# Weight staging in idle activation slots, an earlier and reordered start-up, and priority for the rstd step on Pool, in a two-layer hybrid block kernel

A Trainium2 kernel in Tile, reviewed for correctness before it was run.

## The reference

~~~python
import jax, jax.numpy as jnp
from jax import lax
import numpy as np
D_MODEL = 1024
BATCH = 1
SEQ = 512
DEPTH = 2
N_HEADS_ATTN = 8
HEAD_DIM = 64
ATTN_WIDTH = N_HEADS_ATTN * HEAD_DIM
ROPE_DIM = HEAD_DIM // 4
ROPE_THETA = 500000.0
IDX_HEADS = 8
IDX_DIM = 64
IDX_ROPE_DIM = IDX_DIM // 4
INDEX_TOPK = 256
Q_BLOCK = 64
LRU_WIDTH = 512
LRU_BLOCKS = 8
LRU_BLOCK_DIM = LRU_WIDTH // LRU_BLOCKS
CONV_WIDTH = 4
LRU_C = 8.0
GMLP_WIDTH = 512
GMLP_GROUPS = 8
GMLP_GROUP_DIM = GMLP_WIDTH // GMLP_GROUPS
CHUNK = 128
N_BRANCH = 3
BRANCH_WIDTH = 512
FFN_DIM = 4 * D_MODEL
PLE_DIM = 256
EPS = 1e-6
IN_SPLITS = (ATTN_WIDTH, ATTN_WIDTH, ATTN_WIDTH, IDX_HEADS * IDX_DIM, IDX_DIM, IDX_HEADS,
             LRU_WIDTH, LRU_WIDTH, GMLP_WIDTH, GMLP_WIDTH, N_BRANCH * D_MODEL)
IN_WIDTH = sum(IN_SPLITS)
kernel_name = 'hybrid_dsa_rglru_gmlp_block'
def rms_norm(x, g):
    xf = x.astype(jnp.float32)
    y = xf * lax.rsqrt(jnp.mean(xf * xf, axis=-1, keepdims=True) + EPS)
    return (y * g.astype(jnp.float32)).astype(x.dtype)
def apply_partial_rope(x, positions, rot_dim):
    half = rot_dim // 2
    inv_freq = ROPE_THETA ** (-jnp.arange(half, dtype=jnp.float32) * 2.0 / rot_dim)
    ang = positions.astype(jnp.float32)[..., None] * inv_freq
    cos = jnp.cos(ang)[:, :, None, :].astype(x.dtype)
    sin = jnp.sin(ang)[:, :, None, :].astype(x.dtype)
    x1 = x[..., :half]
    x2 = x[..., half:rot_dim]
    return jnp.concatenate([x1 * cos - x2 * sin, x2 * cos + x1 * sin, x[..., rot_dim:]], axis=-1)
def dsa_attention(q, k, v, qi, ki, wi):
    B, L = q.shape[0], q.shape[1]
    top_k = min(INDEX_TOPK, L // 4)
    nb = L // Q_BLOCK
    key_pos = jnp.arange(L)
    attn_scale = HEAD_DIM ** -0.5
    idx_scale = (IDX_DIM ** -0.5) * (IDX_HEADS ** -0.5)
    ki32 = ki.astype(jnp.float32)
    def to_blocks(a):
        return jnp.moveaxis(a.reshape((B, nb, Q_BLOCK) + a.shape[2:]), 1, 0)
    def one_block(args):
        qb, qib, wib, qpos = args
        dots = jnp.einsum('bqhd,bsd->bqhs', qib.astype(jnp.float32), ki32)
        score = jnp.einsum('bqh,bqhs->bqs', wib.astype(jnp.float32), jax.nn.relu(dots)) * idx_scale
        causal = key_pos[None, :] <= qpos[:, None]
        score = jnp.where(causal[None], score, -jnp.inf)
        _, sel = lax.top_k(score, top_k)
        valid = sel <= qpos[None, :, None]
        kg = jax.vmap(lambda kb, ib: kb[ib])(k, sel)
        vg = jax.vmap(lambda vb, ib: vb[ib])(v, sel)
        logits = jnp.einsum('bqhd,bqkhd->bqhk', qb, kg).astype(jnp.float32) * attn_scale
        logits = jnp.where(valid[:, :, None, :], logits, -jnp.inf)
        prob = jax.nn.softmax(logits, axis=-1).astype(v.dtype)
        return jnp.einsum('bqhk,bqkhd->bqhd', prob, vg)
    qpos_blocks = jnp.arange(L).reshape(nb, Q_BLOCK)
    out = lax.map(one_block, (to_blocks(q), to_blocks(qi), to_blocks(wi), qpos_blocks))
    return jnp.moveaxis(out, 0, 1).reshape(B, L, ATTN_WIDTH)
def causal_depthwise_conv(x, w, b):
    C = x.shape[-1]
    y = lax.conv_general_dilated(x, w.astype(x.dtype)[:, None, :], window_strides=(1,),
                                 padding=((CONV_WIDTH - 1, 0),),
                                 dimension_numbers=('NWC', 'WIO', 'NWC'),
                                 feature_group_count=C)
    return y + b.astype(x.dtype)
def rg_lru(x, w_a, b_a, w_x, b_x, lam):
    B, L, _ = x.shape
    xb = x.reshape(B, L, LRU_BLOCKS, LRU_BLOCK_DIM)
    r = jax.nn.sigmoid(jnp.einsum('bshi,hij->bshj', xb, w_a).reshape(B, L, LRU_WIDTH) + b_a)
    i = jax.nn.sigmoid(jnp.einsum('bshi,hij->bshj', xb, w_x).reshape(B, L, LRU_WIDTH) + b_x)
    log_a = -LRU_C * r.astype(jnp.float32) * jax.nn.softplus(-lam.astype(jnp.float32))
    a = jnp.exp(log_a)
    inp = jnp.sqrt(-jnp.expm1(2.0 * log_a)) * (i * x).astype(jnp.float32)
    def combine(left, right):
        a1, b1 = left
        a2, b2 = right
        return a1 * a2, a2 * b1 + b2
    _, h = lax.associative_scan(combine, (a, inp), axis=1)
    return h.astype(x.dtype)
def chunked_spatial_gating(u, v, w_s, b_s):
    B, L, _ = u.shape
    nc = L // CHUNK
    vg = v.reshape(B, nc, CHUNK, GMLP_GROUPS, GMLP_GROUP_DIM)
    mask = jnp.tril(jnp.ones((CHUNK, CHUNK), dtype=bool))
    w = jnp.where(mask[None], w_s, 0).astype(v.dtype)
    mixed = jnp.einsum('gts,bcsgd->bctgd', w, vg) + jnp.transpose(b_s).astype(v.dtype)[:, :, None]
    return u * mixed.reshape(B, L, GMLP_WIDTH)
def hybrid_layer(x, p_i, positions, g_pre_mix, w_in, conv_w, conv_b, w_rg_a, b_rg_a, w_rg_x, b_rg_x,
                 lru_lambda, g_gmlp_v, w_spatial, b_spatial, w_branch, w_out, g_post_mix,
                 g_pre_ffn, w_ffn_up, w_ffn_down, g_post_ffn, w_ple, w_ple_gate, g_post_ple):
    B, L, D = x.shape
    h = rms_norm(x, g_pre_mix)
    proj = h @ w_in
    offsets = [int(o) for o in np.cumsum(IN_SPLITS)[:-1]]
    q, k, v, qi, ki, wi, xr, gr, zu, zv, gate_logits = jnp.split(proj, offsets, axis=-1)
    q = apply_partial_rope(q.reshape(B, L, N_HEADS_ATTN, HEAD_DIM), positions, ROPE_DIM)
    k = apply_partial_rope(k.reshape(B, L, N_HEADS_ATTN, HEAD_DIM), positions, ROPE_DIM)
    v = v.reshape(B, L, N_HEADS_ATTN, HEAD_DIM)
    qi = apply_partial_rope(qi.reshape(B, L, IDX_HEADS, IDX_DIM), positions, IDX_ROPE_DIM)
    ki = apply_partial_rope(ki[:, :, None, :], positions, IDX_ROPE_DIM)[:, :, 0, :]
    y_a = dsa_attention(q, k, v, qi, ki, wi)
    xr = causal_depthwise_conv(xr, conv_w, conv_b)
    y_b = rg_lru(xr, w_rg_a, b_rg_a, w_rg_x, b_rg_x, lru_lambda) * jax.nn.gelu(gr)
    y_c = chunked_spatial_gating(jax.nn.gelu(zu), rms_norm(jax.nn.gelu(zv), g_gmlp_v), w_spatial, b_spatial)
    ys = jnp.stack([y_a, y_b, y_c], axis=0)
    branch = jnp.einsum('nbsw,nwd->nbsd', ys, w_branch)
    gates = jax.nn.sigmoid(gate_logits.reshape(B, L, N_BRANCH, D))
    merged = jnp.einsum('bsnd,nbsd->bsd', gates, branch)
    x = x + rms_norm(merged @ w_out, g_post_mix)
    h2 = rms_norm(x, g_pre_ffn)
    f = jnp.square(jax.nn.relu(h2 @ w_ffn_up)) @ w_ffn_down
    x = x + rms_norm(f, g_post_ffn)
    ple = (p_i.astype(x.dtype) @ w_ple) * jax.nn.sigmoid(x @ w_ple_gate)
    return x + rms_norm(ple, g_post_ple)
def setup_inputs(seed: int = 0) -> dict:
    key = jax.random.key(seed)
    ks = jax.random.split(key, 32)
    f32 = jnp.float32
    def nrm(k, shape, fan_in):
        return jax.random.normal(k, shape, f32) * (fan_in ** -0.5)
    def gain(k, n):
        return 1.0 + 0.05 * jax.random.normal(k, (DEPTH, n), f32)
    u = jax.random.uniform(ks[10], (DEPTH, LRU_WIDTH), f32, 0.9, 0.999)
    base = u ** (1.0 / LRU_C)
    lru_lambda = jnp.log(base) - jnp.log1p(-base)
    return {
        'x': jax.random.normal(ks[0], (BATCH, SEQ, D_MODEL), f32),
        'p': jax.random.normal(ks[1], (DEPTH, BATCH, SEQ, PLE_DIM), f32),
        'positions': jnp.broadcast_to(jnp.arange(SEQ, dtype=jnp.int32), (BATCH, SEQ)),
        'g_pre_mix': gain(ks[2], D_MODEL),
        'w_in': nrm(ks[3], (DEPTH, D_MODEL, IN_WIDTH), D_MODEL),
        'conv_w': nrm(ks[4], (DEPTH, CONV_WIDTH, LRU_WIDTH), CONV_WIDTH),
        'conv_b': 0.01 * jax.random.normal(ks[5], (DEPTH, LRU_WIDTH), f32),
        'w_rg_a': nrm(ks[6], (DEPTH, LRU_BLOCKS, LRU_BLOCK_DIM, LRU_BLOCK_DIM), LRU_BLOCK_DIM),
        'b_rg_a': 0.01 * jax.random.normal(ks[7], (DEPTH, LRU_WIDTH), f32),
        'w_rg_x': nrm(ks[8], (DEPTH, LRU_BLOCKS, LRU_BLOCK_DIM, LRU_BLOCK_DIM), LRU_BLOCK_DIM),
        'b_rg_x': 0.01 * jax.random.normal(ks[9], (DEPTH, LRU_WIDTH), f32),
        'lru_lambda': lru_lambda,
        'g_gmlp_v': gain(ks[11], GMLP_WIDTH),
        'w_spatial': nrm(ks[12], (DEPTH, GMLP_GROUPS, CHUNK, CHUNK), CHUNK),
        'b_spatial': 1.0 + 0.1 * jax.random.normal(ks[13], (DEPTH, GMLP_GROUPS, CHUNK), f32),
        'w_branch': nrm(ks[14], (DEPTH, N_BRANCH, BRANCH_WIDTH, D_MODEL), BRANCH_WIDTH),
        'w_out': nrm(ks[15], (DEPTH, D_MODEL, D_MODEL), D_MODEL),
        'g_post_mix': gain(ks[16], D_MODEL),
        'g_pre_ffn': gain(ks[17], D_MODEL),
        'w_ffn_up': nrm(ks[18], (DEPTH, D_MODEL, FFN_DIM), D_MODEL),
        'w_ffn_down': nrm(ks[19], (DEPTH, FFN_DIM, D_MODEL), FFN_DIM),
        'g_post_ffn': gain(ks[20], D_MODEL),
        'w_ple': nrm(ks[21], (DEPTH, PLE_DIM, D_MODEL), PLE_DIM),
        'w_ple_gate': nrm(ks[22], (DEPTH, D_MODEL, D_MODEL), D_MODEL),
        'g_post_ple': gain(ks[23], D_MODEL),
    }
def reference(x, p, positions, g_pre_mix, w_in, conv_w, conv_b, w_rg_a, b_rg_a, w_rg_x, b_rg_x,
              lru_lambda, g_gmlp_v, w_spatial, b_spatial, w_branch, w_out, g_post_mix,
              g_pre_ffn, w_ffn_up, w_ffn_down, g_post_ffn, w_ple, w_ple_gate, g_post_ple):
    for i in range(DEPTH):
        x = hybrid_layer(x, p[i], positions, g_pre_mix[i], w_in[i], conv_w[i], conv_b[i],
                         w_rg_a[i], b_rg_a[i], w_rg_x[i], b_rg_x[i], lru_lambda[i], g_gmlp_v[i],
                         w_spatial[i], b_spatial[i], w_branch[i], w_out[i], g_post_mix[i],
                         g_pre_ffn[i], w_ffn_up[i], w_ffn_down[i], g_post_ffn[i],
                         w_ple[i], w_ple_gate[i], g_post_ple[i])
    return x
_drawn_inputs = setup_inputs
def setup_inputs(seed=0):
    import zlib
    import numpy as np
    out = dict(_drawn_inputs(seed))
    spreads = {}
    factors = {'b_rg_a': 64.0, 'b_rg_x': 47.956, 'g_gmlp_v': 2.892, 'conv_b': 2.887}
    for name, (base, spread) in spreads.items():
        noise = np.random.default_rng([zlib.crc32(name.encode()), seed]).standard_normal(out[name].shape)
        drawn = base * np.exp(spread * noise) if base else spread * noise
        out[name] = __import__('jax').numpy.asarray(drawn.astype(out[name].dtype))
    for name, factor in factors.items():
        out[name] = (out[name] * factor).astype(out[name].dtype)
    return out
~~~

## The kernel before

This version passed the check below.

Parts that the change does not touch are left out, as marked.

~~~python
from contextlib import contextmanager
import concourse.bass as bass
import concourse.tile as tile
from concourse import mybir
from concourse._compat import with_exitstack
from concourse.masks import make_identity
F32 = mybir.dt.float32
F32R = mybir.dt.float32r
BF16 = mybir.dt.bfloat16
I32 = mybir.dt.int32
AF = mybir.ActivationFunctionType
ALU = mybir.AluOpType
PSUM = bass.MemoryType.PSUM
DEPTH = 2
S = 512
D = 1024
KT = 8
TOPK = 128
EPS = 1e-6
NEG = -1.0e30
IDX_SCALE = (64 ** -0.5) * (8 ** -0.5)
ATT_SCALE = 64 ** -0.5
TILES = (
# ... lines 24 to 32 left out
TILE_AT = {n: i for i, n in enumerate(TILES)}
V_PRE, V_POST, V_FFN, V_PFFN, V_PPLE = 0, 8, 16, 24, 32
V_CW, V_CB, V_BA, V_BX, V_LAM, V_GV = 40, 56, 60, 64, 68, 72
NVEC = 76
# ... lines 37 to 39 left out
def hybrid_block_kernel(ctx, tc, xT, pT, pos, vec, bsp, freq, w_in, w_tok, w_lru, w_sp, w_br, w_out, w_up, w_dn, w_ple, w_gate, out, depth=DEPTH, dbg=None):
    nc = tc.nc
    V, A, G, PE = nc.vector, nc.scalar, nc.gpsimd, nc.tensor
    cp = ctx.enter_context(tc.tile_pool(name="cp", bufs=1))
    wp = ctx.enter_context(tc.tile_pool(name="wp", bufs=1))
    tp = ctx.enter_context(tc.tile_pool(name="tp", bufs=1))
    ep = ctx.enter_context(tc.tile_pool(name="ep", bufs=1))
    pp = ctx.enter_context(tc.tile_pool(name="pp", bufs=1, space=PSUM))
    uid = [0]
    def nm(p):
        uid[0] += 1
        return f"{p}_{uid[0]}"
    def tmp(dt=F32):
        return tp.tile([128, S], dt, tag="tmp", name=nm("tmp"), bufs=NTMP)
    def small(n, tag="sm", bufs=8):
        return cp.tile([128, n], F32, tag=tag, name=nm(tag), bufs=bufs)
    def bank():
        return pp.tile([128, 512], F32, tag="ps", name=nm("ps"), bufs=8)
    def slot(tag, dt=F32, big=False):
        return cp.tile([128, 4, S] if big else [128, S], dt, tag=tag, name=nm(tag))
    NTMP = 11
    FULL = slice(0, S)
    HALVES = (slice(0, S // 2), slice(S // 2, S))
    def width(r):
        return r.stop - r.start
    NWB = 4
    LAG = 1
    TAIL = 3
    LEAD = 256
    ATT = 13
    TURN = 7
    PICK = 1.7
    WARM = 70
    FIRST = [0, 1, 4]
    for n, tag, bufs in ((4, "sm", 8), (4, "rt", 4), (32, "wi", 2), (8, "m8", 4), (1, "cnt", 4), (4, "sp8", 2), (4, "nsp8", 2), (2, "mx", 8), (8, "gp", 2)):
        small(n, tag, bufs)
    vecs = [(ep if l else cp).tile([128, NVEC], F32, tag=f"vec{l}", name=f"vec{l}") for l in range(depth)]
    ident = ep.tile([128, 128], F32, tag="ident", name="ident")
    make_identity(nc, ident)
    warm = small(1)
    V.memset(warm, 0.0)
    A.activation(warm, warm, AF.Square)
    ones2 = ep.tile([128, 2], F32, tag="ones2", name="ones2")
    V.memset(ones2, 1.0)
    mhalf = ep.tile([128, 4], F32, tag="mhalf", name="mhalf")
    V.memset(mhalf, -0.5)
    BIAS = [ep.tile([128, 128 * (t + 1)], BF16, tag=f"bias{t}", name=f"bias{t}") for t in range(4)]
    V.memset(BIAS[3], 1.0)
    wps = bank()
    for _ in range(WARM):
        PE.matmul(wps[:, 0:64], BIAS[3][:, 0:128], BIAS[3][:, 0:64], start=True, stop=True)
    tri = BIAS[0]
    G.memset(tri, 0.0)
    G.affine_select(out=tri, in_=tri, compare_op=ALU.is_ge, fill=NEG, base=0, pattern=[[-1, 128]], channel_multiplier=1)
    fq = ep.tile([128, 8], F32, tag="fq", name="fq")
    posi = ep.tile([128, 4], I32, tag="posi", name="posi")
    cp.tile([128, LEAD // 4], F32, tag="lead", name="lead")
    X = [cp.tile([128, S], F32, tag=f"X{k}", name=f"X{k}") for k in range(KT)]
    ropeC = cp.tile([128, S], F32, tag="ropeC", name="ropeC")
    ropeS = cp.tile([128, S], F32, tag="ropeS", name="ropeS")
    def rope_tables():
        pf = small(4)
        V.tensor_copy(pf, posi)
        buf = tmp()
        angs = [buf[:, 32 * i:32 * i + 32] for i in range(5)]
        ang = angs.pop()
        a3 = ang.rearrange("p (t f) -> p t f", t=4)
        V.tensor_tensor(a3, pf[:, :, None].to_broadcast([128, 4, 8]), fq[:, None, :].to_broadcast([128, 4, 8]), op=ALU.mult)
        two_pi = 6.283185307179586
        c1 = 6.28125
        c2 = 0.0019340515136718750
        c3 = two_pi - c1 - c2
        magic = 12582912.0
        turns = []
        for dst, quarter in ((ropeC, 0.25), (ropeS, 0.0)):
            n = angs.pop()
            V.tensor_scalar(n, ang, 1.0 / two_pi, quarter, op0=ALU.mult, op1=ALU.add)
            V.tensor_scalar(n, n, magic, magic, op0=ALU.add, op1=ALU.subtract)
            r = angs.pop()
            V.scalar_tensor_tensor(r, n, -c1, ang, op0=ALU.mult, op1=ALU.add)
            V.scalar_tensor_tensor(r, n, -c2, r, op0=ALU.mult, op1=ALU.add)
            V.scalar_tensor_tensor(r, n, -c3, r, op0=ALU.mult, op1=ALU.add)
            V.tensor_scalar(r, r, two_pi * quarter, 3.1415925, op0=ALU.add, op1=ALU.min)
            V.tensor_scalar(r, r, -3.1415925, None, op0=ALU.max)
            A.activation(r, r, AF.Sin)
            r3 = r.rearrange("p (t f) -> p t f", t=4)
            tok = tmp()
            t4 = tok.rearrange("p (t h c) -> p t h c", t=4, h=2)
            V.memset(tok, 1.0 if quarter else 0.0)
            for h in range(2):
                V.tensor_scalar(t4[:, :, h, 0:8], r3, 1.0 if quarter else -1.0, None, op0=ALU.mult)
                V.tensor_copy(t4[:, :, h, 8:16], r3)
            def turn(dst=dst, tok=tok):
                ps = bank()
                for t in range(4):
                    PE.transpose(ps[:, t * 128:(t + 1) * 128], tok[:, t * 128:(t + 1) * 128], ident)
                A.copy(dst, ps)
            turns.append(turn)
        return turns
    order = []
    for l in range(depth):
        def t_in(n, l=l):
            order.append((("in", l, n), w_in[l, TILE_AT[n]]))
        def t_tok(n, l=l):
            for c in range(4):
                order.append((("tok", l, n, c), w_tok[l, n, c]))
        for j in range(4):
            t_in(f"xr{j}")
        t_in("ki")
        for j in range(4):
            t_in(f"qi{j}")
        t_tok(1)
        for j in range(4):
            t_in(f"zu{j}")
        order.append((("sp", l), w_sp[l]))
        for j in range(4):
            t_in(f"gr{j}")
        order.append((("lru", l), w_lru[l]))
        for d in range(8):
            t_in(f"g2_{d}")
# ... lines 160 to 162 left out
        for j in range(4):
            t_in(f"q{j}")
            t_in(f"k{j}")
            t_in(f"g1_{2 * j}")
            order.append((("br", l, 1, j), w_br[l, 1, j]))
            t_in(f"g1_{2 * j + 1}")
        for d in range(8):
            t_in(f"g0_{d}")
        for c in range(4):
            order.append((("br", l, 0, c), w_br[l, 0, c]))
        for d in range(8):
            order.append((("out", l, d), w_out[l, d]))
        def up(hq):
            for i in range(8):
                order.append((("up", l, hq, i), w_up[l, hq * 8 + i]))
        def down(hq):
            for d in range(8):
                order.append((("dn", l, hq, d), w_dn[l, hq, d]))
        up(0)
        up(1)
        down(0)
        up(2)
        down(1)
        up(3)
        down(2)
        down(3)
        for c in range(2):
            order.append((("ple", l, c), w_ple[l, c]))
        for d in range(8):
            order.append((("gate", l, d), w_gate[l, d]))
    prepared = {}
    LA = NWB - 1
    nprep = [0]
    nget = [0]
    def prep():
        i = nprep[0]
        nprep[0] += 1
        key, src = order[i]
        raw = wp.tile([128, 1024], F32, tag="wr", name=nm("wr"), bufs=3)
        nc.sync.dma_start(raw, src)
        if key[0] == "sp":
            r3 = raw.rearrange("p (g t) -> p g t", g=8)
            G.affine_select(out=r3, in_=r3, compare_op=ALU.is_ge, fill=0.0, base=0, pattern=[[0, 8], [1, 128]], channel_multiplier=-1)
        hi = wp.tile([128, 1024], F32R, tag="wh", name=nm("wh"), bufs=NWB)
        lo = wp.tile([128, 1024], F32R, tag="wl", name=nm("wl"), bufs=NWB)
        A.copy(hi, raw)
        V.tensor_sub(lo, raw, f32v(hi))
        prepared[key] = (hi, lo)
    def getw(key, ahead=LA):
        assert order[nget[0]][0] == key, (order[nget[0]][0], key)
        nget[0] += 1
        while nprep[0] < min(nget[0] + ahead, len(order)):
            prep()
        return prepared.pop(key)
    clk = [0.0]
    later = []
    queues = []
    def defer(us, fn):
        later.append((clk[0] + us, uid[0], fn))
        uid[0] += 1
    def behind_products(fn):
        ins = nc.cur_bb.bb.instructions
        n0 = len(ins)
        mark = next(i for i in reversed(ins[:n0]) if i.engine == mybir.EngineType.PE)
        fn()
        for i in nc.cur_bb.bb.instructions[n0:]:
            if i.engine in (mybir.EngineType.Activation, mybir.EngineType.DVE, mybir.EngineType.Pool):
                tc.add_manual_dep(i, mark.name, mybir.DependencyInfo(mybir.DependencyClass.NoSync, mybir.DependencyReason.SCHED_ONLY), reason="behind products")
    def turn_later(us, fn):
        defer(us, lambda: behind_products(fn))
    def run_later(force=False):
        while later:
            later.sort(key=lambda e: e[:2])
            if not force and later[0][0] > clk[0]:
                return
            later.pop(0)[2]()
    def add_task(q, gen):
        q["wait"].append(gen)
    def run_tasks():
        for q in queues:
            while len(q["act"]) < q["max"] and q["wait"]:
                q["act"].append([clk[0], q["wait"].pop(0)])
            for a in list(q["act"]):
# ... lines 246 to 254 left out
    def finish(q):
        run_later(force=True)
        while q["act"] or q["wait"]:
            tick(0.3)
    def mm3(ps, wh, wl, xh, xl, start, stop):
        PE.matmul(ps, wh, xh, start=start, stop=False)
        PE.matmul(ps, wl, xh, start=False, stop=False)
        PE.matmul(ps, wh, xl, start=False, stop=stop)
    def gemm(ps, w, xs, kk, c0=0, st=None, r=FULL):
        h3, l3 = [v.rearrange("p (k c) -> p k c", k=kk) for v in w]
        for k in range(kk):
            if st is not None and k == kk - 2:
                st.partial()
            mm3(ps, h3[:, k, c0:c0 + 128], l3[:, k, c0:c0 + 128], xs[k][0][:, r], xs[k][1][:, r], k == 0, k == kk - 1)
            tick(0.65 * width(r) / S)
    @contextmanager
    def ordered(last):
        cur = nc.cur_bb
        n0 = len(cur.bb.instructions)
        yield
        for i in cur.bb.instructions[n0:]:
            if i.engine in last:
                tc.add_manual_dep(i, last[i.engine], mybir.DependencyInfo(mybir.DependencyClass.NoSync, mybir.DependencyReason.DATA), reason="ordered")
            last[i.engine] = i.name
    def gemm_halves(keys, xs, evac, done):
        ws = [getw(key, LA if i == 0 else 0) for i, key in enumerate(keys)]
        for r in HALVES:
            for i, w in enumerate(ws):
                ps = bank()[:, :S // 2]
                gemm(ps, w, xs, KT, r=r)
                evac(i, r, ps)
                if r is HALVES[1] and nprep[0] < len(order):
                    prep()
            done(r)
    def gemm_arriving(keys, xs, source, ranges, arrived=None, lag=LAG, tail=TAIL):
        n = len(keys)
        ws = [getw(key, 0) for key in keys[:-1]]
        pss = [bank() for _ in keys]
        last = {}
        for r in ranges:
            gen = source(r)
            for k in range(KT):
                with ordered(last):
                    next(gen)
                    todo = [(o, k) for o in range(len(ws))]
                    if len(ws) < n and k == lag:
                        ws.append(getw(keys[-1], 0))
                        todo += [(n - 1, q) for q in range(k + 1)]
                    if r is ranges[-1] and k >= KT - tail:
                        todo = [] if k < KT - 1 else [(o, q) for o in range(n) for q in range(KT - tail, KT)]
                    for i, (o, q) in enumerate(todo):
                        h3, l3 = [v.rearrange("p (k c) -> p k c", k=KT) for v in ws[o]]
                        for m in range(3):
                            PE.matmul(pss[o][:, r], (h3, l3, h3)[m][:, q], xs[q][m // 2][:, r], start=q == 0 and m == 0, stop=q == KT - 1 and m == 2)
                        if r is ranges[-1] and q == KT - 1 and o < n - 1:
                            prep()
                tick(0.65 * len(todo) * width(r) / S)
            if arrived is not None:
                arrived(r)
        while nprep[0] < nget[0] + LA:
            prep()
        return pss
    def split(src, hi, lo, scale=None):
        if scale is None:
            A.copy(hi, src)
            V.tensor_sub(lo, src, f32v(hi))
        else:
            A.activation(hi, src, AF.Copy, scale=scale)
            V.scalar_tensor_tensor(lo, src, scale, f32v(hi), op0=ALU.mult, op1=ALU.subtract)
    sacc = cp.tile([128, S], F32, tag="sacc", name="sacc")
    class Stats:
        def __init__(self, late=()):
            self.late = late
            self.n = {}
            self.q = {}
            self.ps = {}
            self.rt = small(4, "rt", 4)
        def square(self, src, r=FULL):
            n = self.n.setdefault((r.start, r.stop), self.n.get((0, S), 0))
            q = sacc[:, r] if n == 0 else tmp()[:, :width(r)]
            A.activation(q, src, AF.Square)
            self.q[r.start, r.stop] = q
        def accumulate(self, r=FULL):
            n = self.n[r.start, r.stop]
            if 0 < n < (KT - 1 if r in self.late else KT):
                G.tensor_add(sacc[:, r], sacc[:, r], self.q[r.start, r.stop])
            self.n[r.start, r.stop] = n + 1
        def add(self, src, r=FULL):
            self.square(src, r)
            self.accumulate(r)
        def products(self, ps, a, r, start, stop):
            n = width(r) // 128
            for t in range(n):
                PE.matmul(ps[:, 2 * t:2 * t + 2], a[:, t * 128:(t + 1) * 128], ones2, start=start and t == 0, stop=stop and t == n - 1)
        def partial(self, r=FULL):
            self.ps[r.start, r.stop] = bank()
            self.products(self.ps[r.start, r.stop], sacc[:, r], r, True, False)
        def rstd_tok(self, div, r=FULL):
            key = r.start, r.stop
            if r not in self.late:
                ps = bank()
                self.products(ps, sacc[:, r], r, True, True)
            else:
                if key not in self.ps:
                    self.partial(r)
                ps = self.ps[key]
                self.products(ps, self.q[key], r, False, True)
            n = width(r) // 128
            ms = small(4)[:, :n]
            V.tensor_scalar(ms, ps[:, 0:2 * n:2], 1.0 / div, EPS, op0=ALU.mult, op1=ALU.add)
            G.tensor_tensor(self.rt[:, r.start // 128:r.stop // 128], ms, mhalf[:, :n], op=ALU.pow)
        def rstd_bc(self, r=FULL):
            ps = bank()[:, :width(r)]
            for t in range(width(r) // 128):
                c = r.start // 128 + t
                PE.transpose(ps[:, t * 128:(t + 1) * 128], self.rt[:, c:c + 1].to_broadcast([128, 128]), ident)
            return ps
        def row(self, div, dst, wait=2.2):
            def complete(r):
                def tok():
                    self.rstd_tok(div, r)
                    defer(PICK, lambda: A.copy(dst[:, r], self.rstd_bc(r)))
                defer(wait if r.stop == S else 8.0, tok)
            return complete
    class Norm:
        def __init__(self, st, div, tiles):
            self.gens = {}
            self.st, self.div, self.tiles = st, div, tiles
        def complete(self, r):
            def tok():
                self.st.rstd_tok(self.div, r)
                defer(PICK, bc)
            def bc():
                self.gens[r.start] = self.tiles(r, self.st.rstd_bc(r))
            defer(2.2, tok)
        def source(self, r):
            while r.start not in self.gens:
                tick(0.1)
            return self.gens[r.start]
    XS = [(slot(f"xh{k}", F32R), slot(f"xl{k}", F32R)) for k in range(KT)]
    def x_tiles(r, xs, g=None, st=None, ys=None, bc=None, gp=None, on_g=()):
        def updated(d):
            if ys is not None and d < KT:
                if gp is None:
                    V.tensor_mul(ys[d][:, r], ys[d][:, r], bc)
                else:
                    V.scalar_tensor_tensor(ys[d][:, r], ys[d][:, r], gp[:, d:d + 1], bc, op0=ALU.mult, op1=ALU.mult)
                (G if d in on_g else V).tensor_add(X[d][:, r], X[d][:, r], ys[d][:, r])
        updated(0)
        for d in range(KT):
            x = X[d][:, r]
            if xs is not None:
                hi, lo = [v[:, r] for v in xs[d]]
                if g is None:
                    A.copy(hi, x)
                else:
                    A.activation(hi, x, AF.Copy, scale=g[:, d:d + 1])
                if st is not None:
                    st.square(x, r)
            updated(d + 1)
            if st is not None:
                st.accumulate(r)
            if xs is not None:
                if g is None:
                    V.tensor_sub(lo, x, f32v(hi))
                else:
                    V.scalar_tensor_tensor(lo, x, g[:, d:d + 1], f32v(hi), op0=ALU.mult, op1=ALU.subtract)
            yield d
    nc.sync.dma_start(vecs[0], vec[0])
    for k in range(4):
        nc.scalar.dma_start(X[k], xT[k])
    chunks = []
    for key, src in order[:3]:
        raw = wp.tile([128, 1024], F32, tag="wr", name=nm("wr"), bufs=3)
        hi = wp.tile([128, 1024], F32R, tag="wh", name=nm("wh"), bufs=NWB)
        lo = wp.tile([128, 1024], F32R, tag="wl", name=nm("wl"), bufs=NWB)
        prepared[key] = (hi, lo)
        chunks.append((src, raw, hi, lo))
    nprep[0] = 3
    def columns(k):
        return slice(128 * k, 128 * (FIRST + [KT])[FIRST.index(k) + 1])
    for k in FIRST:
        for src, raw, hi, lo in chunks:
            nc.sync.dma_start(raw[:, columns(k)], src[:, columns(k)])
        if k:
            for q in (4, 5) if k < 4 else (6, 7):
                nc.sync.dma_start(X[q], xT[q])
    nc.sync.dma_start(posi, pos)
    nc.sync.dma_start(fq, freq)
    for l in range(1, depth):
        nc.sync.dma_start(vecs[l], vec[l])
    def first_parts(k, which):
        if k in FIRST:
            for src, raw, hi, lo in chunks[which]:
                split(raw[:, columns(k)], hi[:, columns(k)], lo[:, columns(k)])
    for l in range(depth):
        vc = vecs[l]
        def col(c):
            return vc[:, c:c + 1]
        if l == 0:
            st = Stats()
            def gen():
                tiles = x_tiles(FULL, XS, vc[:, V_PRE:V_PRE + 8])
                for k in range(KT):
                    first_parts(k, slice(0, 1))
                    next(tiles)
                    first_parts(k, slice(1, 3))
                    if k == KT - 1:
                        for q in range(KT):
                            st.add(X[q])
                    yield k
            gen0 = gen()
        else:
            st = st_next
        R = cp.tile([128, S], F32, tag="R", name=nm("R"))
        rt = st.rt
        first = gemm_arriving([("in", l, f"xr{j}") for j in range(3)], XS, norm.source if l else lambda r: gen0, HALVES if l else (FULL,), st.row(D, R, 2.2 if l else 3.8), 0, TAIL if l else 1)
        def proj(name, ahead=LA):
            ps = bank()
            gemm(ps, getw(("in", l, name), ahead), XS, KT)
            return ps
        if l == 0:
            turns = rope_tables()
        first.append(proj("xr3"))
        if l == 0:
            for turn in turns:
                turn()
        run_later(force=True)
        Cr, Sr = tmp(), tmp()
        V.tensor_mul(Cr, ropeC, R)
        G.tensor_mul(Sr, ropeS, R)
        SHUF = list(range(8, 16)) + list(range(0, 8)) + list(range(16, 32))
        def rope(ps, n=128):
            t1, u = tmp(), tmp()
            V.tensor_mul(t1[:n], ps[:n], Cr[:n])
            V.stream_shuffle(u[:n], ps[:n], mask=SHUF)
            G.tensor_mul(u[:n], u[:n], Sr[:n])
            G.tensor_add(t1[:n], t1[:n], u[:n])
            return t1
        def tokens(n, fn):
            ws = [[v.rearrange("p (k c) -> p k c", k=2) for v in getw(("tok", l, n, c), LA if c == 0 else 0)] for c in range(4)]
            for t0 in (0, 2):
                pss = [bank(), bank()]
                for k in range(KT):
                    wh, wl = [v[:, k % 2] for v in ws[k // 2]]
                    for t, ps in enumerate(pss, t0):
                        xh, xl = [v[:, t * 128:(t + 1) * 128] for v in XS[k]]
                        for i, (x, w) in enumerate(((xh, wh), (xl, wh), (xh, wl))):
                            PE.matmul(ps, x, w, start=k == 0 and i == 0, stop=k == KT - 1 and i == 2)
                        tick(0.65)
                    if t0 == 2 and k in (1, 3, 5):
                        prep()
                for t, ps in enumerate(pss, t0):
                    fn(t, ps)
        idxq = {"wait": [], "act": [], "max": 1}
        attq = {"wait": [], "act": [], "max": 1}
        queues[:] = [idxq, attq]
        XC = []
        for j in range(4):
            ps = first[j]
            xr = tmp()
            V.tensor_mul(xr, ps, R)
            xc = slot(f"M{4 + j}")
            A.activation(xc, xr, AF.Identity, bias=col(V_CB + j), scale=col(V_CW + 12 + j))
            for i in range(3):
                s = 3 - i
                V.scalar_tensor_tensor(xc[:, s:], xr[:, :S - s], col(V_CW + 4 * i + j), xc[:, s:], op0=ALU.mult, op1=ALU.add)
            xh, xl = slot(f"B{j}", F32R), slot(f"B{4 + j}", F32R)
            XC.append((xc, xh, xl))
            def xc_split(xc=xc, xh=xh, xl=xl):
                A.copy(xh, xc)
                G.tensor_sub(xl, xc, f32v(xh))
            turn_later(12 + 5 * j, xc_split)
        ps = proj("ki")
        kf = rope(ps, 64)
        kih, kil = slot("M0", F32R), slot("M1", F32R)
        def ki_split():
            split(kf[0:64], kih[0:64], kil[0:64])
            A.copy(kih[64:128], kf[0:64])
            A.copy(kil[64:128], f32v(kil[0:64]))
        turn_later(TURN, ki_split)
        wf = tmp()
        A.copy(wf, ps)
        WI = small(32, "wi", 2).rearrange("p (t h) -> p t h", t=4)
        def wi_turn():
            pw = bank()
            for t in range(1, 4):
                PE.transpose(pw[:, t * 128:(t + 1) * 128], wf[:, t * 128:(t + 1) * 128], ident)
            for t in range(1, 4):
                V.tensor_scalar(WI[:, t, :], pw[:, t * 128 + 64:t * 128 + 72], rt[:, t:t + 1], IDX_SCALE, op0=ALU.mult, op1=ALU.mult)
        defer(14, wi_turn)
        def stacked(f, q0, q1):
            for s, q in enumerate((q0, q1)):
                r, other = slice(64 * s, 64 * s + 64), slice(64 - 64 * s, 128 - 64 * s)
                A.copy(q[r], f[r])
                V.tensor_sub(q[other], f[r], f32v(q[r]))
            return q0, q1
        QI = []
        for j in range(4):
            ps = proj(f"qi{j}")
            QI.append((slot(f"A{j}", F32R), slot(f"A{4 + j}", F32R)))
            turn_later(TURN, lambda f=rope(ps), q=QI[j]: stacked(f, *q))
        def qk(a, b, c, d, jobs):
            prs = [(bank(), bank()) for _ in jobs]
            for pr, (t, n) in zip(prs, jobs):
                for s in range(2):
                    PE.matmul(pr[s][:, :n], a[s][:, t * 128:(t + 1) * 128], b[s][:, :n], start=True, stop=False)
# ... lines 562 to 647 left out
        GG = []
        def gelu_gate(j, ahead=LA):
            ps = proj(f"gr{j}", ahead)
            zz = tmp()
# ... lines 652 to 655 left out
        MX = []
# ... lines 657 to 677 left out
        YC = []
# ... lines 679 to 707 left out
        V.tensor_scalar(nsp8, h, -8.0, None, op0=ALU.mult)
        def gate(n, d, ahead=LA):
            ps = proj(f"g{n}_{d}", ahead)
            zz = tmp() if n else slot(f"B{d}")
# ... lines 712 to 731 left out
        YB = []
        AS = []
# ... lines 734 to 758 left out
        MA = [None] * 8
        def branch(n, d, w, y, th):
# ... lines 761 to 765 left out
            else:
                V.scalar_tensor_tensor(th, th, 1.0, ps, op0=ALU.add, op1=ALU.mult)
                (G if n else V).tensor_add(MA[d], MA[d], th)
        def gated(n, ys, first=None, ds=range(8)):
            for d in ds:
                th = first if first is not None and d == 0 else gate(n, d)
# ... lines 772 to 776 left out
        KK = [slot("K0", F32R, True), slot("K1", F32R, True)]
        VV = [slot("V0", F32R, True), slot("V1", F32R, True)]
        Q, YA = [], [None] * 4
        def attention(j):
# ... lines 781 to 783 left out
            L = {}
# ... lines 785 to 868 left out
        for j in range(4):
# ... lines 870 to 880 left out
            if j == 0:
                finish(idxq)
            defer(ATT, lambda j=j: add_task(attq, attention(j)))
            gated(1, YB, ds=range(2 * j, 2 * j + 2))
        TH = [gate(0, d) for d in range(8)]
        finish(attq)
        mh = [slot("K0", F32R, True), slot("K1", F32R, True)]
        ml = [slot("V0", F32R, True), slot("V1", F32R, True)]
        M = []
        for d in range(8):
            if d % 2 == 0:
                w = getw(("br", l, 0, d // 2))
            branch(0, d, w, YA, TH[d])
            hi, lo = mh[d // 4][:, d % 4], ml[d // 4][:, d % 4]
            split(MA[d], hi, lo, scale=0.5)
            M.append((hi, lo))
        Y = [slot(f"M{d}") for d in range(8)]
        st = Stats()
        st2 = Stats()
        def out_evac(d, r, ps):
            st.add(ps, r)
            A.activation(Y[d][:, r], ps, AF.Copy, scale=col(V_POST + d))
        for d in range(5):
            ps = bank()
            gemm(ps, getw(("out", l, d)), M, KT)
            out_evac(d, FULL, ps)
        norm = Norm(st, D, lambda r, bc: x_tiles(r, XS, vc[:, V_FFN:V_FFN + 8], st2, Y, bc, on_g=(1, 3, 5)))
        gemm_halves([("out", l, d) for d in (5, 6, 7)], M, lambda i, r, ps: out_evac(5 + i, r, ps), norm.complete)
        R = cp.tile([128, S], F32, tag="R", name=nm("R"))
        first = gemm_arriving([("up", l, 0, i) for i in range(4)], XS, norm.source, HALVES, st2.row(D, R))
        ps = bank()
        gemm(ps, getw(("up", l, 0, 4)), XS, KT)
        first.append(ps)
        run_later(force=True)
        H = {}
        F = []
        def ffn_up(hq):
            if hq % 2 == 0:
                b = [slot(n, F32R, True) for n in ("K0", "K1", "V0", "V1")]
                H[hq] = [(b[i // 4][:, i % 4], b[2 + i // 4][:, i % 4]) for i in range(8)]
            else:
                H[hq] = [(slot(f"A{i}", F32R), slot(f"B{i}", F32R)) for i in range(8)]
            for i in range(8):
                if hq == 0 and i < 5:
                    ps = first[i]
                else:
                    ps = bank()
                    gemm(ps, getw(("up", l, hq, i)), XS, KT)
                t = tmp()
                V.tensor_mul(t, ps, R)
                V.scalar_tensor_tensor(t, t, 0.0, t, op0=ALU.max, op1=ALU.mult)
                split(t, H[hq][i][0], H[hq][i][1])
        def ffn_down(hq):
            for d in range(8):
                ps = bank()
                gemm(ps, getw(("dn", l, hq, d)), H[hq], KT, st=st3 if (hq, d) == (3, 7) else None)
                if hq == 0:
                    F.append(slot(f"M{d}"))
                    A.copy(F[d], ps)
                else:
                    V.tensor_add(F[d], F[d], ps)
                if hq == 3:
                    st3.add(F[d])
        ffn_up(0)
        ffn_up(1)
# ... lines 946 to 957 left out
        PL = [slot("K0", F32, True), slot("K1", F32, True)]
# ... lines 959 to 966 left out
        gen3 = x_tiles(FULL, XS, ys=F, bc=bc, gp=vc[:, V_PFFN:V_PFFN + 8], on_g=(1, 2, 3, 5, 6))
        first = gemm_arriving([("gate", l, i) for i in range(4)], XS, lambda r: gen3, (FULL,))
        P = [slot(f"B{d}") for d in range(8)]
        st4 = Stats(late=HALVES if l == depth - 1 else ())
        def gate_evac(d, r, ps):
            pd = P[d][:, r]
            A.activation(pd, ps, AF.Tanh, scale=0.5)
            V.scalar_tensor_tensor(pd, pd, 1.0, PL[d // 4][:, d % 4, r], op0=ALU.add, op1=ALU.mult)
            st4.add(pd, r)
        for d in range(5):
            if d < 4:
                ps = first[d]
            else:
                ps = bank()
                gemm(ps, getw(("gate", l, d)), XS, KT)
            gate_evac(d, FULL, ps)
        gp = small(8, "gp", 2)
        V.tensor_scalar(gp, vc[:, V_PPLE:V_PPLE + 8], 0.5, None, op0=ALU.mult)
        if l < depth - 1:
            g_next = vecs[l + 1][:, V_PRE:V_PRE + 8]
            st_next = Stats()
            def tiles(r, bc, P=P, gp=gp, g_next=g_next, st_next=st_next):
                return x_tiles(r, XS, g_next, st_next, P, bc, gp, (1, 3, 5))
        else:
            def tiles(r, bc, P=P, gp=gp):
                return x_tiles(r, None, ys=P, bc=bc, gp=gp, on_g=(0, 3, 6))
        norm = Norm(st4, 4 * D, tiles)
        gemm_halves([("gate", l, d) for d in (5, 6, 7)], XS, lambda i, r, ps: gate_evac(5 + i, r, ps), norm.complete)
    for r in HALVES:
        for d in norm.source(r):
            (nc.sync if d % 2 == 0 else nc.scalar).dma_start(out[d, :, r], X[d][:, r])
_FREQ = [1.0, 0.1939227432012558, 0.03760603070259094, 0.007292664609849453, 0.0014142135623842478, 0.00027424818836152554, 5.3182957344688475e-05, 1.0313385246263351e-05]
def _freq():
    import numpy as np
    return np.tile(np.array(_FREQ, np.float32), (128, 1))
def _pack(inputs):
    import numpy as np
    def c(a):
        return np.ascontiguousarray(a)
    n = {k: np.asarray(v) for k, v in inputs.items()}
    L = DEPTH
    r = {}
    r["xT"] = c(n["x"][0].T).reshape(8, 128, S)
    r["pT"] = c(n["p"][:, 0].transpose(0, 2, 1).reshape(L, 2, 128, S).transpose(0, 2, 1, 3))
    r["pos"] = c(n["positions"].reshape(4, 128).T)
    def cols(a):
        return a.reshape(L, -1, 128).transpose(0, 2, 1)
    r["vec"] = c(np.concatenate(
        [cols(n[k]) for k in ("g_pre_mix", "g_post_mix", "g_pre_ffn", "g_post_ffn", "g_post_ple", "conv_w", "conv_b", "b_rg_a", "b_rg_x", "lru_lambda", "g_gmlp_v")],
        axis=2))
    r["bsp"] = c(n["b_spatial"].reshape(L, 4, 2, 128).transpose(0, 2, 1, 3).reshape(L, 2, 512))
    r["freq"] = _freq()
    def tiles(w, nk):
        m = w.shape[2] // 128
        return c(w.reshape(L, nk, 128, m, 128).transpose(0, 3, 2, 1, 4).reshape(L, m, 128, nk * 128))
    w = n["w_in"]
    q, k, v, qi, ki, wi, rest = np.split(w, np.cumsum([512, 512, 512, 512, 64, 8]).tolist(), axis=2)
    pad = np.zeros((L, D, 56), w.dtype)
    xr_zu, zv, g = np.split(rest, [1536, 2048], axis=2)
    r["w_in"] = tiles(np.concatenate([ki, wi, pad, qi, q, k, xr_zu, g], axis=2), 8)
    r["w_tok"] = c(np.stack([v, zv], 1).reshape(L, 2, 4, 2, 128, 512).transpose(0, 1, 2, 4, 3, 5).reshape(L, 2, 4, 128, 1024))
    lru = np.zeros((L, 128, 8, 128), w.dtype)
# ... lines 1029 to 1041 left out
def kernel(**inputs):
# ... lines 1043 to 1048 left out
    for name, a in _pack(inputs).items():
        arrays[f"in_{name}_dram"] = a
        args[name] = nc.dram_tensor(f"in_{name}_dram", a.shape, mybir.dt.from_np(a.dtype), kind="ExternalInput").ap()
    args["out"] = nc.dram_tensor("out_0_dram", (8, 128, S), F32, kind="ExternalOutput").ap()
# ... lines 1053 to 1058 left out
~~~

## The change

The change shortens three stretches where the tensor engine waits. Weights for the up products `up1` to `up3` of each layer and for `xr1` to `xr3` of layer 1 are split early into activation slots idle at that time, so four weights are ready when normalised columns arrive, and layer 1 takes `xr3` into the arriving group. At start-up the sine table is warmed, the rope tables are built while inputs load, and the X and weight loads are interleaved in consumption order. Scheduling-only edges put each norm's `pow` ahead of the Pool work that follows it.

~~~diff
--- before.py
+++ after.py
@@ -77,9 +77,9 @@
     ident = ep.tile([128, 128], F32, tag="ident", name="ident")
     make_identity(nc, ident)
     warm = small(1)
     V.memset(warm, 0.0)
-    A.activation(warm, warm, AF.Square)
+    A.activation(warm, warm, AF.Sin)
     ones2 = ep.tile([128, 2], F32, tag="ones2", name="ones2")
     V.memset(ones2, 1.0)
     mhalf = ep.tile([128, 4], F32, tag="mhalf", name="mhalf")
     V.memset(mhalf, -0.5)
@@ -97,8 +97,11 @@
     X = [cp.tile([128, S], F32, tag=f"X{k}", name=f"X{k}") for k in range(KT)]
     ropeC = cp.tile([128, S], F32, tag="ropeC", name="ropeC")
     ropeS = cp.tile([128, S], F32, tag="ropeS", name="ropeS")
     def rope_tables():
+        toks = tmp(), tmp()
+        V.memset(toks[0], 1.0)
+        V.memset(toks[1], 0.0)
         pf = small(4)
         V.tensor_copy(pf, posi)
         buf = tmp()
         angs = [buf[:, 32 * i:32 * i + 32] for i in range(5)]
@@ -110,9 +113,9 @@
         c2 = 0.0019340515136718750
         c3 = two_pi - c1 - c2
         magic = 12582912.0
         turns = []
-        for dst, quarter in ((ropeC, 0.25), (ropeS, 0.0)):
+        for dst, quarter, tok in zip((ropeC, ropeS), (0.25, 0.0), toks):
             n = angs.pop()
             V.tensor_scalar(n, ang, 1.0 / two_pi, quarter, op0=ALU.mult, op1=ALU.add)
             V.tensor_scalar(n, n, magic, magic, op0=ALU.add, op1=ALU.subtract)
             r = angs.pop()
@@ -122,11 +125,9 @@
             V.tensor_scalar(r, r, two_pi * quarter, 3.1415925, op0=ALU.add, op1=ALU.min)
             V.tensor_scalar(r, r, -3.1415925, None, op0=ALU.max)
             A.activation(r, r, AF.Sin)
             r3 = r.rearrange("p (t f) -> p t f", t=4)
-            tok = tmp()
             t4 = tok.rearrange("p (t h c) -> p t h c", t=4, h=2)
-            V.memset(tok, 1.0 if quarter else 0.0)
             for h in range(2):
                 V.tensor_scalar(t4[:, :, h, 0:8], r3, 1.0 if quarter else -1.0, None, op0=ALU.mult)
                 V.tensor_copy(t4[:, :, h, 8:16], r3)
             def turn(dst=dst, tok=tok):
@@ -190,8 +191,19 @@
             order.append((("ple", l, c), w_ple[l, c]))
         for d in range(8):
             order.append((("gate", l, d), w_gate[l, d]))
     prepared = {}
+    HOMES = [(("A0", "A1"), ("A2", "A3")), (("A4", "A5"), ("A6", "A7")), (("B0", "B1"), ("B2", "B3"))]
+    guests = {}
+    for l in range(depth):
+        guests.update({("up", l, 0, i + 1): HOMES[i] for i in range(3)})
+        if l:
+            guests.update({("in", l, f"xr{i + 1}"): HOMES[i] for i in range(2)})
+            guests[("in", l, "xr3")] = "V0"
+    def part(w, k):
+        if isinstance(w, list):
+            return w[k // 4][:, (k % 4) * 128:(k % 4 + 1) * 128]
+        return w[:, k * 128:(k + 1) * 128]
     LA = NWB - 1
     nprep = [0]
     nget = [0]
     def prep():
@@ -202,12 +214,20 @@
         nc.sync.dma_start(raw, src)
         if key[0] == "sp":
             r3 = raw.rearrange("p (g t) -> p g t", g=8)
             G.affine_select(out=r3, in_=r3, compare_op=ALU.is_ge, fill=0.0, base=0, pattern=[[0, 8], [1, 128]], channel_multiplier=-1)
-        hi = wp.tile([128, 1024], F32R, tag="wh", name=nm("wh"), bufs=NWB)
-        lo = wp.tile([128, 1024], F32R, tag="wl", name=nm("wl"), bufs=NWB)
-        A.copy(hi, raw)
-        V.tensor_sub(lo, raw, f32v(hi))
+        if key in guests:
+            if guests[key] == "V0":
+                t = slot("V0", F32R, True)
+                hi, lo = [t[:, 0], t[:, 1]], [t[:, 2], t[:, 3]]
+            else:
+                hi, lo = [[slot(n, F32R) for n in part] for part in guests[key]]
+            for h in range(2):
+                split(raw[:, h * 512:(h + 1) * 512], hi[h], lo[h])
+        else:
+            hi = wp.tile([128, 1024], F32R, tag="wh", name=nm("wh"), bufs=NWB)
+            lo = wp.tile([128, 1024], F32R, tag="wl", name=nm("wl"), bufs=NWB)
+            split(raw, hi, lo)
         prepared[key] = (hi, lo)
     def getw(key, ahead=LA):
         assert order[nget[0]][0] == key, (order[nget[0]][0], key)
         nget[0] += 1
@@ -277,14 +297,17 @@
                 tc.add_manual_dep(i, last[i.engine], mybir.DependencyInfo(mybir.DependencyClass.NoSync, mybir.DependencyReason.DATA), reason="ordered")
             last[i.engine] = i.name
     def gemm_halves(keys, xs, evac, done):
         ws = [getw(key, LA if i == 0 else 0) for i, key in enumerate(keys)]
+        n = sum(order[i][0] in guests for i in range(nprep[0], min(nprep[0] + 3, len(order))))
+        for i in range(n):
+            defer(0.3 + 2.4 * i, prep)
         for r in HALVES:
             for i, w in enumerate(ws):
                 ps = bank()[:, :S // 2]
                 gemm(ps, w, xs, KT, r=r)
                 evac(i, r, ps)
-                if r is HALVES[1] and nprep[0] < len(order):
+                if r is HALVES[1] and i >= n and nprep[0] < len(order):
                     prep()
             done(r)
     def gemm_arriving(keys, xs, source, ranges, arrived=None, lag=LAG, tail=TAIL):
         n = len(keys)
@@ -302,11 +325,11 @@
                         todo += [(n - 1, q) for q in range(k + 1)]
                     if r is ranges[-1] and k >= KT - tail:
                         todo = [] if k < KT - 1 else [(o, q) for o in range(n) for q in range(KT - tail, KT)]
                     for i, (o, q) in enumerate(todo):
-                        h3, l3 = [v.rearrange("p (k c) -> p k c", k=KT) for v in ws[o]]
+                        hi, lo = [part(v, q) for v in ws[o]]
                         for m in range(3):
-                            PE.matmul(pss[o][:, r], (h3, l3, h3)[m][:, q], xs[q][m // 2][:, r], start=q == 0 and m == 0, stop=q == KT - 1 and m == 2)
+                            PE.matmul(pss[o][:, r], (hi, lo, hi)[m], xs[q][m // 2][:, r], start=q == 0 and m == 0, stop=q == KT - 1 and m == 2)
                         if r is ranges[-1] and q == KT - 1 and o < n - 1:
                             prep()
                 tick(0.65 * len(todo) * width(r) / S)
             if arrived is not None:
@@ -321,8 +344,14 @@
         else:
             A.activation(hi, src, AF.Copy, scale=scale)
             V.scalar_tensor_tensor(lo, src, scale, f32v(hi), op0=ALU.mult, op1=ALU.subtract)
     sacc = cp.tile([128, S], F32, tag="sacc", name="sacc")
+    urgent = []
+    def urgent_first():
+        ins = nc.cur_bb.bb.instructions
+        for at, name in urgent:
+            for i in [i for i in ins[at:at + 600] if i.engine == mybir.EngineType.Pool][:8]:
+                tc.add_manual_dep(i, name, mybir.DependencyInfo(mybir.DependencyClass.NoSync, mybir.DependencyReason.SCHED_ONLY), reason="urgent")
     class Stats:
         def __init__(self, late=()):
             self.late = late
             self.n = {}
@@ -362,8 +391,10 @@
             n = width(r) // 128
             ms = small(4)[:, :n]
             V.tensor_scalar(ms, ps[:, 0:2 * n:2], 1.0 / div, EPS, op0=ALU.mult, op1=ALU.add)
             G.tensor_tensor(self.rt[:, r.start // 128:r.stop // 128], ms, mhalf[:, :n], op=ALU.pow)
+            ins = nc.cur_bb.bb.instructions
+            urgent.append((len(ins), ins[-1].name))
         def rstd_bc(self, r=FULL):
             ps = bank()[:, :width(r)]
             for t in range(width(r) // 128):
                 c = r.start // 128 + t
@@ -419,11 +450,11 @@
                     V.tensor_sub(lo, x, f32v(hi))
                 else:
                     V.scalar_tensor_tensor(lo, x, g[:, d:d + 1], f32v(hi), op0=ALU.mult, op1=ALU.subtract)
             yield d
-    nc.sync.dma_start(vecs[0], vec[0])
-    for k in range(4):
-        nc.scalar.dma_start(X[k], xT[k])
+    nc.scalar.dma_start(posi, pos)
+    nc.scalar.dma_start(fq, freq)
+    nc.scalar.dma_start(vecs[0], vec[0])
     chunks = []
     for key, src in order[:3]:
         raw = wp.tile([128, 1024], F32, tag="wr", name=nm("wr"), bufs=3)
         hi = wp.tile([128, 1024], F32R, tag="wh", name=nm("wh"), bufs=NWB)
@@ -432,18 +463,17 @@
         chunks.append((src, raw, hi, lo))
     nprep[0] = 3
     def columns(k):
         return slice(128 * k, 128 * (FIRST + [KT])[FIRST.index(k) + 1])
-    for k in FIRST:
-        for src, raw, hi, lo in chunks:
-            nc.sync.dma_start(raw[:, columns(k)], src[:, columns(k)])
-        if k:
-            for q in (4, 5) if k < 4 else (6, 7):
-                nc.sync.dma_start(X[q], xT[q])
-    nc.sync.dma_start(posi, pos)
-    nc.sync.dma_start(fq, freq)
+    for what in ("0a", 0, "0b", "0c", 1, "1a", "1b", "1c", 2, 3, "4a", 4, "4b", "4c", 5, 6, 7):
+        if isinstance(what, int):
+            nc.sync.dma_start(X[what], xT[what])
+        else:
+            src, raw = chunks["abc".index(what[1])][:2]
+            nc.sync.dma_start(raw[:, columns(int(what[0]))], src[:, columns(int(what[0]))])
     for l in range(1, depth):
         nc.sync.dma_start(vecs[l], vec[l])
+    turns = rope_tables()
     def first_parts(k, which):
         if k in FIRST:
             for src, raw, hi, lo in chunks[which]:
                 split(raw[:, columns(k)], hi[:, columns(k)], lo[:, columns(k)])
@@ -460,26 +490,30 @@
                     next(tiles)
                     first_parts(k, slice(1, 3))
                     if k == KT - 1:
                         for q in range(KT):
-                            st.add(X[q])
+                            st.square(X[q])
+                            if q:
+                                V.tensor_add(sacc, sacc, st.q[0, S])
+                            st.n[0, S] = q + 1
                     yield k
             gen0 = gen()
         else:
             st = st_next
         R = cp.tile([128, S], F32, tag="R", name=nm("R"))
         rt = st.rt
-        first = gemm_arriving([("in", l, f"xr{j}") for j in range(3)], XS, norm.source if l else lambda r: gen0, HALVES if l else (FULL,), st.row(D, R, 2.2 if l else 3.8), 0, TAIL if l else 1)
+        first = gemm_arriving([("in", l, f"xr{j}") for j in range(4 if l else 3)], XS, norm.source if l else lambda r: gen0, HALVES if l else (FULL,), st.row(D, R, 2.2 if l else 2.8), 0, TAIL if l else 1)
         def proj(name, ahead=LA):
             ps = bank()
             gemm(ps, getw(("in", l, name), ahead), XS, KT)
             return ps
         if l == 0:
-            turns = rope_tables()
-        first.append(proj("xr3"))
-        if l == 0:
             for turn in turns:
                 turn()
+        if l == 0:
+            first.append(proj("xr3"))
+        else:
+            pki = proj("ki", LA - 1)
         run_later(force=True)
         Cr, Sr = tmp(), tmp()
         V.tensor_mul(Cr, ropeC, R)
         G.tensor_mul(Sr, ropeS, R)
@@ -524,9 +558,9 @@
             def xc_split(xc=xc, xh=xh, xl=xl):
                 A.copy(xh, xc)
                 G.tensor_sub(xl, xc, f32v(xh))
             turn_later(12 + 5 * j, xc_split)
-        ps = proj("ki")
+        ps = pki if l else proj("ki")
         kf = rope(ps, 64)
         kih, kil = slot("M0", F32R), slot("M1", F32R)
         def ki_split():
             split(kf[0:64], kih[0:64], kil[0:64])
@@ -908,9 +942,9 @@
         gemm_halves([("out", l, d) for d in (5, 6, 7)], M, lambda i, r, ps: out_evac(5 + i, r, ps), norm.complete)
         R = cp.tile([128, S], F32, tag="R", name=nm("R"))
         first = gemm_arriving([("up", l, 0, i) for i in range(4)], XS, norm.source, HALVES, st2.row(D, R))
         ps = bank()
-        gemm(ps, getw(("up", l, 0, 4)), XS, KT)
+        gemm(ps, getw(("up", l, 0, 4), LA - 1), XS, KT)
         first.append(ps)
         run_later(force=True)
         H = {}
         F = []
@@ -994,8 +1028,9 @@
         gemm_halves([("gate", l, d) for d in (5, 6, 7)], XS, lambda i, r, ps: gate_evac(5 + i, r, ps), norm.complete)
     for r in HALVES:
         for d in norm.source(r):
             (nc.sync if d % 2 == 0 else nc.scalar).dma_start(out[d, :, r], X[d][:, r])
+    urgent_first()
 _FREQ = [1.0, 0.1939227432012558, 0.03760603070259094, 0.007292664609849453, 0.0014142135623842478, 0.00027424818836152554, 5.3182957344688475e-05, 1.0313385246263351e-05]
 def _freq():
     import numpy as np
     return np.tile(np.array(_FREQ, np.float32), (128, 1))
~~~

## The check

The check is the build for the chip, then a run in the instruction-level simulator with its race detector on. The run must end, and the outputs must be finite and agree with the reference within bounds. The ways it can end:

A. it passes
B. a data race: two accesses to the same memory (SBUF, PSUM or DRAM) that nothing orders, a PSUM bank conflict among them
C. a semaphore race: a wait that different increments can meet, or an increment or clear that is not ordered with a wait and can change what the wait sees
D. deadlock or hang: instructions wait on each other for ever, whether the build finds the cycle, the simulator stops, or the run times out
E. NaN or inf turns up in an output or on the way
F. wrong values: finite, but they differ from the reference by more than the check allows
G. a read of memory that was never written or still holds another tile's data, or an access out of bounds
H. the build refuses the kernel: no space, an operand or instruction that the hardware rules do not allow, or a check of the builder such as low-precision accumulation
I. the chip stops the program with an error

## The review, before the run

**Guest slots, up projections.** `getw(out5, LA)` prepares through `up0`. The next three order entries are `up1` to `up3`, so `n` is 3 and all use `HOMES` (A0 to A7, B0 to B3).
- The deferred preps fire at 0.3, 2.7 and 5.1. The first half alone ticks 3 × 8 × 0.325 = 7.8.
- TH sits in B, and its last reader is `branch(0, d, w, YA, TH[d])`. The split of `MA` also precedes the first out product. QI ends at `finish(idxq)` and the attention tasks end at `finish(attq)`.
- The next visible writers of A and B are `H[1]` in `ffn_up(1)`, after `gemm_arriving` has read the guests. Lifetimes nest in code order on one-buffer tags.

**Guest slots, layer 1.** The gate stage prepares through `xr0`; `xr1` to `xr3` are guests in A0 to A7 and V0.
- `P` is in B and `PL` in K0/K1, so neither collides. `H[3]` in A ended with `ffn_down(3)`, and `H[2]` in V0 ended earlier.
- Hidden lines may put p in V0, but the assertion in `getw` forces the ple weights before the gate weights.
- VV and QI take those tags later, after the arriving group.
- For the last layer `nprep` equals `len(order)`, so `n` is 0 and nothing is prepared.

**List weights.** Plain `gemm` calls `rearrange` and would fail on a list. Guest keys are only `up 0,1..3` and layer-1 `xr1..xr3`, and both are consumed in `gemm_arriving` through `part`. Four pieces of 128 columns per 512-wide half match the two splits of `raw`. Every byte of each guest is written. The comprehension variable `part` does not leak over the function.

**wh/wl, four slots.** In the out stage out5, out6, out7 and up0 make 4. In the arriving group up0 plus up4, up5, up6 make 4. In layer 1 xr0, ki, qi0, qi1 make 4. `LA - 1` adds no prep at `up4` or `pki`. The next call with LA drops one weight before it adds one.

**PSUM, eight banks.** Layer 1 holds four `first` banks, `pki`, and one or two transient rstd banks: 7 at most. The arriving group holds four banks plus the half's `bc` and one row bank, as the up stage already did. The second half's `start` clears bits only after the first half's group has ended.

**Order of `getw`.** After four xr keys, layer 1 asks for `ki`, which is next. Layer 0 still takes `xr3` then `ki`. Only `xc_split` moves later relative to the qi work (about 5.2), far ahead of the lru stage.

**tmp, 11 slots.** `toks` (2), `buf` (1) and seven squares make 10 without any release. The memsets write `toks` fully before the partial writes and the transposes.

**Start-up.** The load list names X0 to X7 once each, and three column ranges for each of three chunks, covering 0:1024. `posi` and `fq` are loaded before `rope_tables()`. In `gen`, `st.n[0, S] = q + 1` keeps `sacc` for q = 0 only, so all eight squares are summed.

**`urgent_first`.** This place deserves the least trust. `at` is the list length just after `pow`, so each edge runs from a later Pool instruction back to an earlier one on the same engine. `ordered` and `behind_products` add edges in the same direction. Every edge points backwards in code order, and slots are taken in code order per tag, so the code order stays a legal schedule. A cycle would need the instruction list to shift or change block between the record and the end, and no visible line does that. Two pows on one `rt` tile write disjoint columns.

**Numerics.** The products, their order of accumulation within a bank, and the split are unchanged. `Sin` of the zeroed `warm` is harmless. No new tag or SBUF space is added.

Chances: A 86%, B 2%, C 0.5%, D 5%, E 0.5%, F 1.5%, G 1.5%, H 2.5%, I 0.5%.

Forecast: A

## The result

The version passed the check. It also gave the right result on a Trainium2 chip.

## Why

The run passed in the simulator and the result on the chip was right. The reasons below come from reading the code. No run with a part left out is shown.

**Guest slots.** The up weights go to A0–A7 and B0–B3 through deferred `prep` calls made on entry to `gemm_halves`.
- In code order, every visible reader of `TH` in B has been issued by then, because `branch(0, d, w, YA, TH[d])` stands before the out products.
- The guests are read in `gemm_arriving`, before `ffn_up(1)` takes A and B again as `H[1]`.
- In the gate stage, `P` holds B and `PL` holds K0 and K1. The guests for `xr1` to `xr3` take A0–A7 and V0, whose visible users `H[3]` and `H[2]` were last read in `ffn_down(3)` and `ffn_down(2)`.
- Each of these tags has one buffer. Deferring the same preps before the branch loop would make a guest in B2 wait for a `TH` reader issued after it, which invites a cycle (not run).

**Weights as lists.** `part` handles both shapes of weight, but plain `gemm` calls `v.rearrange` and takes no list. The guest keys are `up 0,1..3` and the layer-1 `xr1..xr3`, all consumed by `gemm_arriving`. The guard `if l:` matters here. Without it, layer 0's `xr3`, which goes through `proj`, would reach `rearrange` as a Python list and the build would stop (not run).

**wh and wl, four buffers each.** The arriving group prepares up4, up5 and up6 beside up0, which makes four. `getw(("up", l, 0, 4), LA - 1)` adds none. `getw` for up5 then asks for two, up7 and the first weight of the next quarter. By that time the products of up0 and up4 are issued, so up5, up6 and these two make four again. In layer 1 the same count holds for xr0, ki, qi0 and qi1.

**Layer 0 sum of squares.** `square` writes `sacc` only while its count is zero, and the new loop no longer calls `accumulate`. The line `st.n[0, S] = q + 1` replaces that bookkeeping. Left out, every square would land in `sacc`, and `V.tensor_add(sacc, sacc, st.q[0, S])` would double the latest one. The norm would be wrong and still finite (not run).

**PSUM halves.** In layer 1 four groups now arrive in two column halves of one bank each. The PSUM page of the Trainium skill says that the first matmul of a group clears the written-bits of the whole bank in the quadrants it writes, and not the data. This is harmless because all of the first half's products precede the second half's start, and `tail` delays products only in the last range.

**Start-up loads.** The list of loads names X0 to X7 once each and all nine column pieces of the three chunks. `posi` and `fq` are loaded before `rope_tables()` reads them. Both `toks` are filled completely before their partial writes and the transposes.

**Edges of `urgent_first`.** `urgent.append((len(ins), ins[-1].name))` follows the `pow` directly, so the edges start from later Pool instructions and point back to it. `behind_products` uses the call in the same direction. All such edges agree with code order, so they add no cycle to it. Swapping the two arguments' roles would have made the `pow` wait for its successors.

**Not settled.** The attention, LRU and ple lines are left out, so their use of the shared tags rests on the passing run. Nothing shown says whether the change made the kernel faster, or which of the urgent edges altered the schedule.

## On a chip

The version gave the right result on the chip, so values are settled for that run; a simulator pass alone might have left open, for instance, the activation table in use, since the ScalarE page of the Trainium skill says that a function missing from the active set gives wrong values without a fault. That the back end loads a set before each use that needs one is also stated there; no table load is visible in the code.

## The review in hindsight

The forecast was right. What decided it was the order of slot lifetimes: the last reader of `TH` in `branch(0, d, w, YA, TH[d])` comes before the deferred preps, and the guests are read before `ffn_up(1)`. The check that every guest key is consumed in `gemm_arriving` closed the build failure that lists would cause in `gemm`. The direction of the urgent edges was read correctly and rightly named the least trusted place.

One step was loose: "The next call with LA drops one weight before it adds one." After the `LA - 1` call, the next `getw` with `LA` prepares two weights, not one, because one step of look-ahead was skipped. The count still closes at four, since two weights, up0 and up4, are finished by then. Comparing `nprep` with `nget + 3` at that call would have shown it.

## What to carry to other kernels

When buffers are lent to a second use, place the last reader of the old content, the first write of the guest, the guest's last reader and the next owner in code order for every stage and layer, and count the look-ahead from the real indices. When a value changes its shape, such as a tile becoming a list of halves, find every consumer by key. Check that each manual scheduling edge points from later code to earlier code. If a loop bypasses a helper that keeps a counter, check that it updates the counter itself.
